# A change to a kernel

A Trainium2 kernel in Tile. Each change is traced through the code before it is run; then its result is given, and at the end why.

## The inputs

From the reference program:

~~~python
D_MODEL = 2048
BATCH = 1
SEQ = 256
DEPTH = 1
HEAD_DIM = 64
FOX_HEADS = D_MODEL // (2 * HEAD_DIM)
SWA_Q_HEADS = D_MODEL // (2 * HEAD_DIM)
SWA_KV_HEADS = SWA_Q_HEADS // 4
D_MIX = (FOX_HEADS + SWA_Q_HEADS) * HEAD_DIM
WINDOW = 128
SWA_BLOCK = WINDOW
Q_BLOCK = 128
D_FF = 5632
ROPE_THETA = 10000.0
EPS = 1e-6
SPLIT_SIZES = (
    FOX_HEADS * HEAD_DIM,
    FOX_HEADS * HEAD_DIM,
    FOX_HEADS * HEAD_DIM,
    FOX_HEADS,
    SWA_Q_HEADS * HEAD_DIM,
    SWA_KV_HEADS * HEAD_DIM,
    SWA_KV_HEADS * HEAD_DIM,
)
D_IN_PROJ = sum(SPLIT_SIZES)
SPLIT_POINTS = tuple(int(v) for v in np.cumsum(SPLIT_SIZES)[:-1])
kernel_name = "hybrid_fox_swa_sink_macaron"
_drawn_inputs = setup_inputs
def setup_inputs(seed: int = 0) -> dict:
    key = jax.random.key(seed)
    ks = jax.random.split(key, 24)
    f32 = jnp.float32
    def w(k, shape, fan_in):
        return jax.random.normal(k, shape, f32) * (fan_in ** -0.5)
    def gain(k, shape):
        return 1.0 + 0.02 * jax.random.normal(k, shape, f32)
    x = jax.random.normal(ks[0], (BATCH, SEQ, D_MODEL), f32)
    positions = jnp.broadcast_to(jnp.arange(SEQ, dtype=jnp.int32), (BATCH, SEQ))
    return {
        "x": x,
        "positions": positions,
        "norm_ffn1_g": gain(ks[1], (DEPTH, D_MODEL)),
        "ffn1_w_gate": w(ks[2], (DEPTH, D_MODEL, D_FF), D_MODEL),
        "ffn1_w_up": w(ks[3], (DEPTH, D_MODEL, D_FF), D_MODEL),
        "ffn1_w_down": w(ks[4], (DEPTH, D_FF, D_MODEL), D_FF),
        "norm_mix_g": gain(ks[5], (DEPTH, D_MODEL)),
        "w_in": w(ks[6], (DEPTH, D_MODEL, D_IN_PROJ), D_MODEL),
        "b_forget": 0.1 * jax.random.normal(ks[7], (DEPTH, FOX_HEADS), f32),
        "fox_q_norm_g": gain(ks[8], (DEPTH, HEAD_DIM)),
        "fox_k_norm_g": gain(ks[9], (DEPTH, HEAD_DIM)),
        "swa_q_norm_g": gain(ks[10], (DEPTH, HEAD_DIM)),
        "swa_k_norm_g": gain(ks[11], (DEPTH, HEAD_DIM)),
        "swa_sinks": 0.5 * jax.random.normal(ks[12], (DEPTH, SWA_Q_HEADS), f32),
        "out_norm_fox_g": gain(ks[13], (DEPTH, FOX_HEADS * HEAD_DIM)),
        "out_norm_swa_g": gain(ks[14], (DEPTH, SWA_Q_HEADS * HEAD_DIM)),
        "w_out": w(ks[15], (DEPTH, D_MIX, D_MODEL), D_MIX),
        "norm_ffn2_g": gain(ks[16], (DEPTH, D_MODEL)),
        "ffn2_w_gate": w(ks[17], (DEPTH, D_MODEL, D_FF), D_MODEL),
        "ffn2_w_up": w(ks[18], (DEPTH, D_MODEL, D_FF), D_MODEL),
        "ffn2_w_down": w(ks[19], (DEPTH, D_FF, D_MODEL), D_FF),
    }
def setup_inputs(seed=0):
    import zlib
    import numpy as np
    out = dict(_drawn_inputs(seed))
    spreads = {}
    factors = {'norm_ffn1_g': 5.153,
     'b_forget': 3.38,
     'fox_q_norm_g': 8.0,
     'fox_k_norm_g': 8.0,
     'swa_q_norm_g': 5.567,
     'swa_k_norm_g': 6.031,
     'swa_sinks': 41.767,
     'out_norm_fox_g': 112.254,
     'out_norm_swa_g': 117.55,
     'norm_ffn2_g': 29.043}
    for name, (base, spread) in spreads.items():
        noise = np.random.default_rng([zlib.crc32(name.encode()), seed]).standard_normal(out[name].shape)
        drawn = base * np.exp(spread * noise) if base else spread * noise
        out[name] = __import__('jax').numpy.asarray(drawn.astype(out[name].dtype))
    for name, factor in factors.items():
        out[name] = (out[name] * factor).astype(out[name].dtype)
    return out
~~~

## The kernel

This version passes the check below. Lines that stand in the diff are not repeated here, as marked.

~~~python
from contextlib import ExitStack
import numpy as np
import concourse.bass as bass
import concourse.tile as tile
from concourse import mybir
from concourse._compat import with_exitstack
F32 = mybir.dt.float32
F32R = mybir.dt.float32r
I32 = mybir.dt.int32
AF = mybir.ActivationFunctionType
ALU = mybir.AluOpType
AX = mybir.AxisListType
P = 128
D = 2048
SEQ = 256
NT = SEQ // P
KD = D // P
FF = 5632
KF = FF // P
HD = 64
NH = 16
NKV = 4
# ... lines 23 to 33 stand in the diff
TWO_PI = 2.0 * np.pi
INV_2PI = float(np.float32(1.0 / TWO_PI))
RND = 1.5 * 2.0**23
def _short(x, bits):
    m, e = np.frexp(x)
    return float(np.ldexp(np.round(np.ldexp(m, bits)), e - bits))
P1 = _short(TWO_PI, 12)
P2 = _short(TWO_PI - P1, 12)
P3 = float(np.float32(TWO_PI - P1 - P2))
def _residue(x):
    r = x - TWO_PI * np.round(x / TWO_PI)
    a = _short(r, 12)
    return a, float(np.float32(r - a))
Q1A, Q1B = _residue(2.0**9)
Q2A, Q2B = _residue(2.0**20)
@with_exitstack
def hybrid_layer(ctx: ExitStack, tc: tile.TileContext, a: dict, out: bass.AP):
    nc = tc.nc
    keep = ctx.enter_context(tc.tile_pool(name="keep", bufs=1))
    wp = ctx.enter_context(tc.tile_pool(name="wp", bufs=2))
    ps = ctx.enter_context(tc.tile_pool(name="ps", bufs=2, space=bass.MemoryType.PSUM))
    def acc_tile():
        return ps.tile([P, 2, 512], F32, tag="acc", name="acc", bufs=2)
    def small_ps():
        return ps.tile([P, 512], F32, tag="sm", name="sm", bufs=4)
    def weights(src, n):
        m = n // 2
        with tc.high_priority():
            raw = wp.tile([P, 2048], F32, tag="raw", name="raw", bufs=3)
            nc.sync.dma_start(raw[:, :n], src)
            parts = []
            for i in range(2):
                r = raw[:, i * m : (i + 1) * m]
                hi = wp.tile([P, 1024], F32R, tag="whi", name="whi", bufs=3)
                lo = wp.tile([P, 1024], F32R, tag="wlo", name="wlo", bufs=3)
                nc.scalar.copy(hi[:, :m], r)
                nc.vector.tensor_tensor(
                    out=lo[:, :m], in0=r, in1=hi[:, :m].bitcast(F32), op=ALU.subtract
                )
                parts.append((hi, lo))
        return parts
# ... lines 75 to 87 stand in the diff
        halves = [half_u(0), half_u(1)]
# ... lines 89 to 96 stand in the diff
        nc.vector.tensor_scalar(
            out=t.bitcast(I32), in0=x.bitcast(I32), scalar1=1, scalar2=None,
            op0=ALU.logical_shift_right,
        )
        nc.vector.tensor_scalar(
            out=y.bitcast(I32), in0=t.bitcast(I32), scalar1=-1.0, scalar2=float(0x5F3759DF),
            op0=ALU.mult, op1=ALU.add,
        )
        for _ in range(3):
            nc.vector.tensor_tensor(out=t, in0=y, in1=y, op=ALU.mult)
            nc.vector.tensor_tensor(out=t, in0=t, in1=xh, op=ALU.mult)
            nc.vector.scalar_tensor_tensor(
# ... lines 109 to 190 stand in the diff
            for k in range(4):
                kk = kg * 4 + k
                hi, lo = parts[k // 2]
                m = slice((k % 2) * width, (k % 2 + 1) * width)
                sk = src(kt0 + kk)
                for t in range(NT):
                    ts_ = slice(t * P, (t + 1) * P)
                    mm3(
                        acc[:, t, :width],
                        sk[:, 0, ts_], sk[:, 1, ts_], hi[:, m], lo[:, m],
                        start=first and kk == 0, stop=last and kk == nk - 1,
# ... lines 202 to 243 stand in the diff
        pf = ap_.tile([P, NT], F32, name="pf")
        nc.vector.tensor_copy(pf, pos)
        ang = ap_.tile([P, NT, 32], F32, name="ang")
        invf = cst[:, C_INVF : C_INVF + 32]
        for t in range(NT):
            nc.vector.tensor_scalar_mul(ang[:, t, :], invf, pf[:, t : t + 1])
        ang = ang.rearrange("p t j -> p (t j)")
        part = ap_.tile([P, 3, n2], F32, tag="sq", name="part")
        cnt = ap_.tile([P, 2, n2], F32, tag="qr", name="cnt")
        tmp = ap_.tile([P, 3, n2], F32, tag="qp", name="tmp")
        def rounded(dst, src, magic, scale=1.0):
            nc.vector.tensor_scalar(out=dst, in0=src, scalar1=scale, scalar2=magic, op0=ALU.mult, op1=ALU.add)
            nc.vector.tensor_scalar(out=dst, in0=dst, scalar1=-magic, scalar2=None, op0=ALU.add)
        def reduced(x, k):
            rounded(k, x, RND, INV_2PI)
            for c in (P1, P2, P3):
                nc.vector.scalar_tensor_tensor(out=x, in0=k, scalar=-c, in1=x, op0=ALU.mult, op1=ALU.add)
        rounded(tmp[:, 0, :], ang, RND * 2.0**20)
        rounded(tmp[:, 1, :], ang, RND * 2.0**9)
        nc.vector.tensor_tensor(out=part[:, 0, :], in0=ang, in1=tmp[:, 1, :], op=ALU.subtract)
        nc.vector.tensor_tensor(out=tmp[:, 1, :], in0=tmp[:, 1, :], in1=tmp[:, 0, :], op=ALU.subtract)
        nc.vector.tensor_scalar_mul(cnt[:, 0, :], tmp[:, 1, :], 2.0**-9)
        nc.vector.tensor_scalar_mul(cnt[:, 1, :], tmp[:, 0, :], 2.0**-20)
        nc.vector.tensor_scalar_mul(part[:, 1, :], cnt[:, 0, :], Q1A)
        nc.vector.tensor_scalar_mul(part[:, 2, :], cnt[:, 1, :], Q2A)
        reduced(part, tmp)
        red = part[:, 0, :]
        for i in (1, 2):
            nc.vector.tensor_tensor(out=red, in0=red, in1=part[:, i, :], op=ALU.add)
        for i, q in ((0, Q1B), (1, Q2B)):
            nc.vector.scalar_tensor_tensor(
                out=red, in0=cnt[:, i, :], scalar=q, in1=red, op0=ALU.mult, op1=ALU.add
            )
        reduced(red, tmp[:, 0, :])
        pi_in = 3.1415925
        nc.vector.tensor_scalar(out=red, in0=red, scalar1=pi_in, scalar2=-pi_in, op0=ALU.min, op1=ALU.max)
        nc.vector.scalar_tensor_tensor(
            out=part[:, 1, :], in0=red, scalar=-1.0, in1=red, op0=ALU.mult, op1=ALU.max
        )
        nc.vector.tensor_scalar(
            out=part[:, 1, :], in0=part[:, 1, :], scalar1=-1.0, scalar2=float(np.pi / 2), op0=ALU.mult, op1=ALU.add
        )
        trig = ap_.tile([P, 2, NT, 32], F32, name="trig")
        nc.scalar.activation(trig.rearrange("p s t j -> p s (t j)"), part[:, 0:2, :], AF.Sin)
        sin_, cos_ = trig[:, 0], trig[:, 1]
        def rope_tables(name, gcol):
            g = vec[:, gcol : gcol + HD]
            ga = g[:, 0:32].unsqueeze(1).broadcast_to([P, NT, 32])
            gb = g[:, 32:64].unsqueeze(1).broadcast_to([P, NT, 32])
            tb = ap_.tile([P, 4, NT, 32], F32, name=name)
            for i, (x, y) in enumerate(((cos_, ga), (sin_, gb), (cos_, gb), (sin_, ga))):
                nc.vector.tensor_tensor(out=tb[:, i], in0=x, in1=y, op=ALU.mult)
            return tb
        tq = rope_tables("tq", V_SQ)
# ... lines 298 to 309 stand in the diff
            for j in range(4):
                scores(j, 0, b0[:, j * P : (j + 1) * P])
            nc.vector.tensor_tensor(
                out=s0, in0=b0.rearrange("p (j k) -> p j k", j=4),
                in1=m_caus.unsqueeze(1).broadcast_to([P, 4, P]), op=ALU.add,
            )
            for jj in range(2):
                b1 = small_ps()
                for j in range(2):
                    scores(2 * jj + j, 1, b1[:, j * SEQ : (j + 1) * SEQ])
                nc.vector.tensor_tensor(
                    out=s1_[:, 2 * jj : 2 * jj + 2, :], in0=b1.rearrange("p (j k) -> p j k", j=2),
                    in1=mask.unsqueeze(1).broadcast_to([P, 2, SEQ]), op=ALU.add,
                )
            nm = ap_.tile([P, 2, 4], F32, tag="nm", name="nm", bufs=3)
            for i, s in ((0, s0), (1, s1_)):
                nc.vector.tensor_reduce(out=nm[:, i, :], in_=s, axis=AX.X, op=ALU.max, negate=True)
            den = ap_.tile([P, 2, 4], F32, tag="den", name="den", bufs=3)
            if nsk is not None:
                nb = nsk.unsqueeze(1).broadcast_to([P, 2, 4])
                nc.vector.tensor_tensor(out=nm, in0=nm, in1=nb, op=ALU.min)
            for i, s in ((0, s0), (1, s1_)):
                for j in range(4):
                    nc.scalar.activation(
                        s[:, j, :], s[:, j, :], AF.Exp, bias=nm[:, i, j : j + 1],
                        accum_out=den[:, i, j : j + 1],
                    )
            if nsk is not None:
                es = ap_.tile([P, 2, 4], F32, tag="es", name="es", bufs=3)
                nc.vector.tensor_tensor(out=es, in0=nm, in1=nb, op=ALU.subtract)
                nc.scalar.activation(es, es, AF.Exp)
# ... lines 341 to 366 stand in the diff
            token_major(acc, um, 0, KD, lambda kg: a["ws"][c, kg], width=SWC)
            for t in range(NT):
                nc.scalar.mul(prs[:, t, c * SWC : (c + 1) * SWC], acc[:, t, :SWC], rm[:, t : t + 1])
        z = ap_.tile([P, NT, NH], F32, name="z")
        za = ap_.tile([P, NT, NH], F32, name="za")
        nc.vector.tensor_tensor(
            out=z, in0=prs[:, :, 0:NH], in1=vec[:, V_BF : V_BF + NH].unsqueeze(1).broadcast_to([P, NT, NH]), op=ALU.add
        )
        nc.vector.scalar_tensor_tensor(out=za, in0=z, scalar=-1.0, in1=z, op0=ALU.mult, op1=ALU.min)
        nc.scalar.activation(za, za, AF.Exp)
        nc.vector.tensor_scalar_add(za, za, 1.0)
        nc.scalar.activation(za, za, AF.Ln)
        nc.vector.scalar_tensor_tensor(out=z, in0=z, scalar=0.0, in1=za, op0=ALU.min, op1=ALU.subtract)
        cf = ap_.tile([P, NT, NH], F32, name="cf")
        pc = small_ps()
        nc.tensor.matmul(pc[:, 0:NH], lhsT=tri, rhs=z[:, 0, :], start=True, stop=True)
        nc.tensor.matmul(pc[:, NH : 2 * NH], lhsT=ones, rhs=z[:, 0, :], start=True, stop=False)
        nc.tensor.matmul(pc[:, NH : 2 * NH], lhsT=tri, rhs=z[:, 1, :], start=False, stop=True)
        nc.vector.tensor_copy(cf.rearrange("p t j -> p (t j)"), pc[:, 0 : 2 * NH])
        nqk = NH + NKV
        ssw = ap_.tile([P, NT, nqk], F32, name="ssw")
        for t in range(NT):
            sq = ap_.tile([P, nqk * HD], F32, tag="sq", name="sq", bufs=1)
            nc.scalar.activation(sq, prs[:, t, NH : NH + nqk * HD], AF.Square)
            nc.vector.tensor_reduce(
                out=ssw[:, t, :], in_=sq.rearrange("p (j e) -> p j e", e=HD), axis=AX.X, op=ALU.add
            )
        rw = mean_rsqrt(ap_, ssw.rearrange("p t j -> p (t j)"), NT * nqk, HD, "rw")
        rw = rw.rearrange("p (t j) -> p t j", t=NT)
        nc.vector.tensor_scalar_mul(rw[:, :, 0:NH], rw[:, :, 0:NH], HD**-0.5)
        qkT = ap_.tile([P, 16, SEQ], F32, tag="aT", name="qkT")
        qT, kz = qkT[:, 0:8, :], qkT[:, 8 : 8 + NKV, :]
        nc.gpsimd.memset(kz, 0.0)
        for t in range(NT):
            qr = ap_.tile([P, nqk, HD], F32, tag="qr", name="qr")
            qp = ap_.tile([P, nqk // 2, P], F32, tag="qp", name="qp")
            tr = ap_.tile([P, NH, 32], F32, tag="sq", name="tr")
            pq = prs[:, t, NH : NH + nqk * HD].rearrange("p (j e) -> p j e", e=HD)
            for j0, nj, tb in ((0, NH, tq), (NH, NKV, tk)):
                js = slice(j0, j0 + nj)
                x1, x2 = pq[:, js, 0:32], pq[:, js, 32:64]
                tab = [tb[:, i, t].unsqueeze(1).broadcast_to([P, nj, 32]) for i in range(4)]
                for es_, xa, ta, xb, tb_, op in (
                    (slice(0, 32), x1, tab[0], x2, tab[1], ALU.subtract),
                    (slice(32, 64), x2, tab[2], x1, tab[3], ALU.add),
                ):
                    o_ = qr[:, js, es_]
                    w_ = tr[:, 0:nj, :]
                    nc.vector.tensor_tensor(out=o_, in0=xa, in1=ta, op=ALU.mult)
                    nc.vector.tensor_tensor(out=w_, in0=xb, in1=tb_, op=ALU.mult)
                    nc.vector.tensor_tensor(out=o_, in0=o_, in1=w_, op=op)
            rb_ = rw[:, t, :].unsqueeze(2).broadcast_to([P, nqk, HD])
            for aa in range(2):
                js = slice(aa * 8, aa * 8 + 8)
                nc.vector.tensor_tensor(
                    out=qp[:, aa * 4 : aa * 4 + 4, :].rearrange("p g (b e) -> p b g e", b=2),
                    in0=qr[:, js, :].rearrange("p (b g) e -> p b g e", b=2),
                    in1=rb_[:, js, :].rearrange("p (b g) e -> p b g e", b=2), op=ALU.mult,
                )
            nc.vector.tensor_tensor(
                out=qp[:, 8:10, :].rearrange("p a (b e) -> p (a b) e", b=2),
                in0=qr[:, NH:nqk, :], in1=rb_[:, NH:nqk, :], op=ALU.mult,
            )
            ts_ = slice(t * P, (t + 1) * P)
            for aa in range(2):
                bt = small_ps()
                for g in range(4):
                    nc.tensor.transpose(bt[:, g * P : (g + 1) * P], qp[:, aa * 4 + g, :], ident)
                nc.scalar.copy(qT[:, aa * 4 : aa * 4 + 4, ts_], bt.rearrange("p (g k) -> p g k", g=4))
            bt = small_ps()
            for aa in range(2):
                nc.tensor.transpose(bt[:, aa * P : (aa + 1) * P], qp[:, 8 + aa, :], ident)
# ... lines 439 to 445 stand in the diff
            def sc(j, blk, o_):
                nk = SEQ if blk else P
                nc.tensor.matmul(
# ... lines 449 to 463 stand in the diff
            for i in range(2):
                acc = acc_tile()
                token_major(acc, um, 0, KD, lambda kg: a["wf"][hf, i, kg])
                pr = ap_.tile([P, NT, 512], F32, tag="pr", name="pr", bufs=2)
                for t in range(NT):
                    nc.scalar.mul(pr[:, t, :], acc[:, t, :], rm[:, t : t + 1])
                ssf = ap_.tile([P, NT, 8], F32, tag="ssf", name="ssf", bufs=2)
                for t in range(NT):
                    sq = ap_.tile([P, 512], F32, tag="sq", name="sq")
                    nc.scalar.activation(sq, pr[:, t, :], AF.Square)
                    nc.vector.tensor_reduce(
                        out=ssf[:, t, :], in_=sq.rearrange("p (j e) -> p j e", e=HD), axis=AX.X, op=ALU.add
                    )
                rf = mean_rsqrt(ap_, ssf.rearrange("p t j -> p (t j)"), NT * 8, HD, "rf")
                if i == 0:
                    nc.vector.tensor_scalar_mul(rf, rf, HD**-0.5)
                rf = rf.rearrange("p (t j) -> p t j", t=NT)
                qa = ap_.tile([P, NT, 8, HD + 2], F32, tag=("qr", "qp")[i], name="qa")
                for t in range(NT):
                    nc.vector.tensor_tensor(
                        out=qa[:, t, :, 0:HD], in0=pr[:, t, :].rearrange("p (j e) -> p j e", e=HD),
                        in1=rf[:, t, :].unsqueeze(2).broadcast_to([P, 8, HD]), op=ALU.mult,
                    )
                nc.gpsimd.memset(qa[:, :, :, HD + 1 - i : HD + 2 - i], -1.0 if i == 0 else 1.0)
                nc.vector.tensor_copy(
                    qa[:, :, :, HD + i : HD + i + 1].rearrange("p t j o -> p t (j o)"),
                    cf[:, :, hf * 8 : hf * 8 + 8],
                )
                gcol = (V_FQ, V_FK)[i]
                for t in range(NT):
                    for jj in range(2):
                        bt = small_ps()
                        for j in range(4):
                            nc.tensor.transpose(
                                bt[0 : HD + 2, j * P : (j + 1) * P], qa[:, t, jj * 4 + j, :], ident
                            )
                        nc.scalar.mul(
                            aug[:, i, jj * 4 : jj * 4 + 4, t * P : (t + 1) * P],
                            bt[0 : HD + 2, :].rearrange("p (j k) -> p j k", j=4),
                            vec[0 : HD + 2, gcol : gcol + 1],
                        )
            acc = acc_tile()
            token_major(acc, um, 0, KD, lambda kg: a["wf"][hf, 2, kg])
# ... lines 507 to 512 stand in the diff
                        o_, lhsT=aug[:, 0, jj * 4 + j, blk * P : (blk + 1) * P], rhs=aug[:, 1, jj * 4 + j, 0:nk],
# ... lines 514 to 584 stand in the diff
    for col, g in (
        (V_G1, norm_ffn1_g), (V_GM, norm_mix_g), (V_G2, norm_ffn2_g), (V_GF, out_norm_fox_g), (V_GS, out_norm_swa_g),
    ):
        n = g.shape[1] // P
        vec[:, col : col + n] = g[0].reshape(n, P).T
    vec[:, V_BF : V_BF + NH] = b_forget[0]
    vec[:, V_SINK : V_SINK + NH] = swa_sinks[0]
    vec[:, V_SQ : V_SQ + HD] = swa_q_norm_g[0]
    vec[:, V_SK : V_SK + HD] = swa_k_norm_g[0]
    vec[:HD, V_FQ] = fox_q_norm_g[0]
    vec[:HD, V_FK] = fox_k_norm_g[0]
    vec[HD : HD + 2, V_FQ : V_FK + 1] = 1.0
    d["vec"] = vec
    cst = np.zeros((P, C_END), f32)
    i, j = np.arange(P)[:, None], np.arange(P)[None, :]
# ... lines 600 to 607 stand in the diff
def kernel(**inputs):
    import concourse.bacc as bacc
    from concourse.bass_utils import run_bass_kernel_spmd
    arrays = _arrays(**{k: np.asarray(v) for k, v in inputs.items()})
    nc = bacc.Bacc("TRN2", target_bir_lowering=False, num_devices=1)
    aps = {
# ... lines 614 to 621 stand in the diff
~~~

## The check

Each version is built for the chip and then run in the instruction-level simulator with its race detector on. The run must end, and the outputs must be finite and agree with the reference within bounds. A version can fail by a data race, a semaphore race, a deadlock, NaN or inf, wrong values, a read of memory that it has not written, or a refusal by the build. The simulator fills memory that was never written with NaN and refuses most reads of bytes that still belong to an earlier tile. Tile gives a tile its slot at its first write; tiles of one tag take their slots in the order in which the code first writes them, while other ready work may be reordered; a deadlock over slots is found when the kernel is built.

## Change 1, to the kernel above

~~~diff
--- before.py
+++ after.py
@@ -23,11 +23,11 @@
 EPS = 1e-6
 NSW = 16 + NH * HD + 2 * NKV * HD
 SWC = NSW // 4
-CW_A = 256
-NCH_A = FF // CW_A
+CW = 256
+NCH = FF // CW
 NEG = -3.0e38
-C_ID, C_ONE, C_TRI, C_PREV, C_CAUS, C_INVF = 0, 128, 256, 384, 512, 640
-C_END = 672
+C_ID, C_ONE, C_TRI, C_MSK, C_INVF = 0, 128, 256, 384, 896
+C_END = 928
 V_G1, V_GM, V_G2, V_GF, V_GS = 0, 16, 32, 48, 56
 V_BF, V_SINK, V_SQ, V_SK, V_FQ, V_FK = 64, 80, 96, 160, 224, 225
 V_END = 226
@@ -75,13 +75,14 @@
     cst = keep.tile([P, C_END], F32, name="cst")
     vec = keep.tile([P, V_END], F32, name="vec")
     pos = keep.tile([P, NT], I32, name="pos")
-    h = keep.tile([P, NT, D], F32, name="h")
+    h = keep.tile([P, KD, SEQ], F32, name="h")
     ident = cst[:, C_ID : C_ID + P]
     ones = cst[:, C_ONE : C_ONE + P]
     tri = cst[:, C_TRI : C_TRI + P]
-    m_prev = cst[:, C_PREV : C_PREV + P]
-    m_caus = cst[:, C_CAUS : C_CAUS + P]
-    nc.sync.dma_start(vec, a["vec"])
+    m_swa = cst[:, C_MSK : C_MSK + SEQ]
+    m_fox = cst[:, C_MSK + SEQ : C_MSK + 2 * SEQ]
+    m_caus = m_fox[:, P:SEQ]
+    nc.scalar.dma_start(vec, a["vec"])
     def half_u(i):
         return keep.tile([P, 8, 2, SEQ], F32R, tag="u%d" % i, name="u%d" % i, bufs=1)
     def new_u():
@@ -89,8 +90,8 @@
         return lambda k: halves[k // 8][:, k % 8]
     def tiles_of(t):
         return lambda k: t[:, k]
-    def rsqrt(pool, x, n, tag):
-        y = pool.tile([P, n], F32, tag=tag + "y", name=tag + "y")
+    def rsqrt(pool, x, n, tag, ytag):
+        y = pool.tile([P, n], F32, tag=ytag + "y", name=ytag + "y")
         t = pool.tile([P, n], F32, tag=tag + "t", name=tag + "t")
         xh = pool.tile([P, n], F32, tag=tag + "h", name=tag + "h")
         nc.vector.tensor_scalar_mul(xh, x, -0.5)
@@ -109,82 +110,97 @@
                 out=y, in0=t, scalar=1.5, in1=y, op0=ALU.add, op1=ALU.mult
             )
         return y
-    def mean_rsqrt(pool, ssq, n, width, tag):
+    def mean_rsqrt(pool, ssq, n, width, tag, ytag=None):
         x = pool.tile([P, n], F32, tag=tag + "x", name=tag + "x")
         nc.vector.tensor_scalar(
             out=x, in0=ssq, scalar1=1.0 / width, scalar2=EPS, op0=ALU.mult, op1=ALU.add
         )
-        return rsqrt(pool, x, n, tag)
+        return rsqrt(pool, x, n, tag, ytag or tag)
     def split_scaled(dst, src, gain):
         nc.scalar.mul(dst[:, 0, :], src, gain)
         nc.vector.scalar_tensor_tensor(
             out=dst[:, 1, :], in0=src, scalar=gain, in1=dst[:, 0, :].bitcast(F32),
             op0=ALU.mult, op1=ALU.subtract,
         )
-    def transposed_parts(dst, k0, nk, src, gcol):
-        for kk in range(0, nk, 2):
-            pt = small_ps()
-            for j in range(2):
-                for t in range(NT):
-                    nc.tensor.transpose(
-                        pt[:, j * SEQ + t * P : j * SEQ + (t + 1) * P],
-                        src[:, t, (kk + j) * P : (kk + j + 1) * P],
-                        ident,
-                    )
-            for j in range(2):
-                split_scaled(
-                    dst(k0 + kk + j), pt[:, j * SEQ : (j + 1) * SEQ], vec[:, gcol + kk + j : gcol + kk + j + 1]
+    def add_squares(ssq, src, first):
+        if first:
+            nc.scalar.activation(ssq, src, AF.Square)
+            return
+        sq = sp.tile([P, 2, SEQ], F32, tag="sqh", name="sqh", bufs=2)
+        nc.scalar.activation(sq, src, AF.Square)
+        nc.gpsimd.tensor_tensor(out=ssq, in0=ssq, in1=sq, op=ALU.add)
+    def rstd_rows(ssq, width, tag):
+        pb = small_ps()
+        for i in range(2):
+            nc.tensor.matmul(pb[:, :SEQ], lhsT=ones, rhs=ssq[:, i, :], start=(i == 0), stop=(i == 1))
+        return mean_rsqrt(sp, pb[:, :SEQ], SEQ, width, "rows", tag)
+    def rstd_tokens(ssq, width, tag):
+        pb = small_ps()
+        for t in range(NT):
+            for i in range(2):
+                nc.tensor.matmul(
+                    pb[:, t : t + 1], lhsT=ssq[:, i, t * P : (t + 1) * P], rhs=ones[:, 0:1],
+                    start=(i == 0), stop=(i == 1),
                 )
-    def sums_of_squares(pool, ssq, col, src, n):
-        junk = pool.tile([P, 1024], F32, tag="junk", name="junk", bufs=1)
-        nc.scalar.activation(junk[:, :n], src, AF.Square, accum_out=ssq[:, col : col + 1])
-    def rows_of(pool, r):
-        pb = small_ps()
-        dg = pool.tile([P, NT, P], F32, tag="dg", name="dg", bufs=1)
-        for t in range(NT):
-            nc.vector.tensor_scalar_mul(dg[:, t, :], ident, r[:, t : t + 1])
-            nc.tensor.matmul(pb[:, t * P : (t + 1) * P], lhsT=ones, rhs=dg[:, t, :], start=True, stop=True)
-        rb = pool.tile([P, SEQ], F32, tag="rb", name="rb", bufs=1)
-        nc.scalar.copy(rb, pb[:, :SEQ])
-        return rb
+        return mean_rsqrt(sp, pb[:, :NT], NT, width, tag, tag)
     def mm3(o, shi, slo, mhi, mlo, start, stop):
         nc.tensor.matmul(o, lhsT=shi, rhs=mhi, start=start, stop=False)
         nc.tensor.matmul(o, lhsT=shi, rhs=mlo, start=False, stop=False)
         nc.tensor.matmul(o, lhsT=slo, rhs=mhi, start=False, stop=stop)
-    def gate_up(pool, u, rb, hT, wg, wu):
-        for c in range(NCH_A):
+    def column_major(acc, w, u, k0, k, last):
+        hi, lo = w
+        for j in range(2):
+            s = slice(k0 * CW + j * P, k0 * CW + (j + 1) * P)
+            nc.tensor.matmul(acc[:, j, :], lhsT=hi[:, s], rhs=u(k), start=(k == 0), stop=False)
+            nc.tensor.matmul(
+                acc[:, j, 0:SEQ], lhsT=lo[:, s], rhs=u(k)[:, 0, :], start=False, stop=(k == last - 1)
+            )
+    def columns(acc, src, nk, u):
+        for b in range(0, nk, 8):
+            n = min(8, nk - b)
+            parts = weights(src[:, b * CW : (b + n) * CW], n * CW)
+            for k in range(n):
+                column_major(acc, parts[k // 4], u, k % 4, b + k, nk)
+    def halves_sum(pool, acc, tag):
+        t = pool.tile([P, 2, SEQ], F32, tag=tag, name=tag, bufs=1 if tag == "tu" else 2)
+        nc.scalar.copy(t, acc[:, :, SEQ:])
+        nc.vector.tensor_tensor(out=t, in0=acc[:, :, 0:SEQ], in1=t, op=ALU.add)
+        return t
+    def gated(pool, acc, rb, hT, c):
+        rbb = rb.unsqueeze(1).broadcast_to([P, 2, SEQ])
+        v = {}
+        for nm in ("g", "u"):
+            v[nm] = halves_sum(pool, acc[nm], "t" + nm)
+            nc.vector.tensor_tensor(out=v[nm], in0=v[nm], in1=rbb, op=ALU.mult)
+        nc.scalar.activation(v["g"], v["g"], AF.Silu)
+        nc.vector.tensor_tensor(out=v["u"], in0=v["u"], in1=v["g"], op=ALU.mult)
+        hs = hT[:, 2 * c : 2 * c + 2, :, :]
+        nc.scalar.copy(hs[:, :, 0, :], v["u"])
+        nc.vector.tensor_tensor(
+            out=hs[:, :, 1, :], in0=v["u"], in1=hs[:, :, 0, :].bitcast(F32), op=ALU.subtract
+        )
+    def gate_up(pool, u, rb, hT, wg, wu, c0=0):
+        for c in range(c0, NCH):
             acc = {}
             for nm, w in (("g", wg), ("u", wu)):
                 acc[nm] = acc_tile()
-                for kh in range(2):
-                    parts = weights(w[c, kh], 8 * CW_A)
-                    for k in range(8):
-                        kk = kh * 8 + k
-                        hi, lo = parts[k // 4]
-                        for j in range(2):
-                            s = slice((k % 4) * CW_A + j * P, (k % 4) * CW_A + (j + 1) * P)
-                            nc.tensor.matmul(
-                                acc[nm][:, j, :], lhsT=hi[:, s], rhs=u(kk), start=(kk == 0), stop=False,
-                            )
-                            nc.tensor.matmul(
-                                acc[nm][:, j, 0:SEQ], lhsT=lo[:, s], rhs=u(kk)[:, 0, :],
-                                start=False, stop=(kk == KD - 1),
-                            )
-            rbb = rb.unsqueeze(1).broadcast_to([P, 2, SEQ])
-            v = {}
-            for nm in ("g", "u"):
-                t = pool.tile([P, 2, SEQ], F32, tag="t" + nm, name="t" + nm, bufs=1)
-                nc.scalar.copy(t, acc[nm][:, :, SEQ:])
-                nc.vector.tensor_tensor(out=t, in0=acc[nm][:, :, 0:SEQ], in1=t, op=ALU.add)
-                nc.vector.tensor_tensor(out=t, in0=t, in1=rbb, op=ALU.mult)
-                v[nm] = t
-            nc.scalar.activation(v["g"], v["g"], AF.Silu)
-            nc.vector.tensor_tensor(out=v["u"], in0=v["u"], in1=v["g"], op=ALU.mult)
-            hs = hT[:, 2 * c : 2 * c + 2, :, :]
-            nc.scalar.copy(hs[:, :, 0, :], v["u"])
-            nc.vector.tensor_tensor(
-                out=hs[:, :, 1, :], in0=v["u"], in1=hs[:, :, 0, :].bitcast(F32), op=ALU.subtract
-            )
+                columns(acc[nm], w[c], KD, u)
+            gated(pool, acc, rb, hT, c)
+    def down(pool, hT, w, done):
+        for c in range(KD // 2):
+            acc = acc_tile()
+            columns(acc, w[c], KF, tiles_of(hT))
+            t = halves_sum(pool, acc, "tg")
+            hc = h[:, 2 * c : 2 * c + 2, :]
+            nc.vector.scalar_tensor_tensor(out=hc, in0=t, scalar=0.5, in1=hc, op0=ALU.mult, op1=ALU.add)
+            done(c, hc)
+    def into(u, ssq, gcol):
+        def done(c, hc):
+            for i in range(2):
+                k = 2 * c + i
+                split_scaled(u(k), h[:, k, :], vec[:, gcol + k : gcol + k + 1])
+            add_squares(ssq, hc, c == 0)
+        return done
     def token_major(acc, src, kt0, nk, w_of, first=True, last=True, width=512):
         for kg in range(nk // 4):
             parts = weights(w_of(kg), 4 * width)
@@ -202,42 +218,41 @@
                     )
     sp = ctx.enter_context(tc.tile_pool(name="sp", bufs=1))
     u1 = new_u()
+    ss1 = sp.tile([P, 2, SEQ], F32, tag="ss", name="ss1")
     with tc.tile_pool(name="f1", bufs=1) as fp:
         hT = fp.tile([P, KF, 2, SEQ], F32R, name="hT1")
-        for q in range(8):
-            xq = fp.tile([P, 2, SEQ], F32, tag="xq", name="xq", bufs=4)
-            nc.sync.dma_start(xq, a["xT"][:, 2 * q : 2 * q + 2, :])
-            for i in range(2):
-                k = 2 * q + i
-                split_scaled(u1(k), xq[:, i, :], vec[:, V_G1 + k : V_G1 + k + 1])
-        nc.scalar.dma_start(h, a["x"])
+        take = into(u1, ss1, V_G1)
+        acc = {"g": acc_tile(), "u": acc_tile()}
+        raw, hi, lo = {}, {}, {}
+        for c in range(8):
+            with tc.high_priority():
+                nc.sync.dma_start(h[:, 2 * c : 2 * c + 2, :], a["xT"][:, 2 * c : 2 * c + 2, :])
+                take(c, h[:, 2 * c : 2 * c + 2, :])
+            for nm in ("g", "u"):
+                with tc.high_priority():
+                    if c % 4 == 0:
+                        raw[nm] = wp.tile([P, 2048], F32, tag="raw", name="raw", bufs=3)
+                    if c % 2 == 0:
+                        hi[nm] = wp.tile([P, 1024], F32R, tag="whi", name="whi", bufs=3)
+                        lo[nm] = wp.tile([P, 1024], F32R, tag="wlo", name="wlo", bufs=3)
+                    r = raw[nm][:, c % 4 * 512 : c % 4 * 512 + 512]
+                    s = slice(c % 2 * 512, c % 2 * 512 + 512)
+                    nc.sync.dma_start(r, a["w%s1" % nm][0][:, c * 512 : (c + 1) * 512])
+                    nc.scalar.copy(hi[nm][:, s], r)
+                    nc.vector.tensor_tensor(
+                        out=lo[nm][:, s], in0=r, in1=hi[nm][:, s].bitcast(F32), op=ALU.subtract
+                    )
+                for k in range(2):
+                    column_major(acc[nm], (hi[nm], lo[nm]), u1, c % 2 * 2 + k, 2 * c + k, KD)
         nc.scalar.dma_start(cst, a["cst"])
         nc.scalar.dma_start(pos, a["pos"])
-        ss1 = sp.tile([P, NT * 2], F32, name="ss1")
-        for t in range(NT):
-            for q in range(2):
-                sums_of_squares(sp, ss1, t * 2 + q, h[:, t, q * 1024 : (q + 1) * 1024], 1024)
-        s1 = sp.tile([P, NT], F32, name="s1")
-        nc.vector.tensor_reduce(out=s1, in_=ss1.rearrange("p (t q) -> p t q", q=2), axis=AX.X, op=ALU.add)
-        rb1 = rows_of(sp, mean_rsqrt(sp, s1, NT, D, "r1"))
-        gate_up(sp, u1, rb1, hT, a["wg1"], a["wu1"])
+        rb1 = rstd_rows(ss1, D, "rb")
+        gated(fp, acc, rb1, hT, 0)
+        gate_up(fp, u1, rb1, hT, a["wg1"], a["wu1"], 1)
         um = new_u()
-        ssm = sp.tile([P, NT, 4], F32, name="ssm")
-        for c in range(4):
-            acc = acc_tile()
-            token_major(acc, tiles_of(hT), 0, KF, lambda kg: a["wd1"][c, kg])
-            cs = slice(c * 512, (c + 1) * 512)
-            for t in range(NT):
-                nc.vector.scalar_tensor_tensor(
-                    out=h[:, t, cs], in0=acc[:, t, :], scalar=0.5, in1=h[:, t, cs],
-                    op0=ALU.mult, op1=ALU.add,
-                )
-            transposed_parts(um, 4 * c, 4, h[:, :, cs], V_GM + 4 * c)
-            for t in range(NT):
-                sums_of_squares(sp, ssm[:, t, :], c, h[:, t, cs], 512)
-    sm = sp.tile([P, NT], F32, name="sm_")
-    nc.vector.tensor_reduce(out=sm, in_=ssm, axis=AX.X, op=ALU.add)
-    rm = mean_rsqrt(sp, sm, NT, D, "rm")
+        ssm = sp.tile([P, 2, SEQ], F32, tag="ss", name="ssm")
+        down(fp, hT, a["wd1"], into(um, ssm, V_GM))
+    rm = rstd_tokens(ssm, D, "rm")
     with tc.tile_pool(name="mix", bufs=1) as mp:
         ap_ = mp
         n2 = NT * 32
@@ -298,12 +313,7 @@
         tk = rope_tables("tk", V_SK)
         nsink = ap_.tile([P, NH], F32, name="nsink")
         nc.vector.tensor_scalar_mul(nsink, vec[:, V_SINK : V_SINK + NH], -1.0)
-        msk = ap_.tile([P, 2, 2, P], F32, name="msk")
-        nc.vector.memset(msk[:, 1, 0, :], 0.0)
-        nc.vector.tensor_copy(msk[:, 0, 0, :], m_prev)
-        for i in range(2):
-            nc.vector.tensor_copy(msk[:, i, 1, :], m_caus)
-        def softmax_pv(scores, mask, vals, obank, ocol, nsk=None):
+        def softmax_pv(scores, mask, vals, dst, nsk=None):
             s0 = ap_.tile([P, 4, P], F32, tag="s0", name="s0", bufs=2)
             s1_ = ap_.tile([P, 4, SEQ], F32, tag="s1", name="s1", bufs=2)
             b0 = small_ps()
@@ -341,26 +351,25 @@
                 nc.vector.tensor_tensor(out=den, in0=den, in1=es, op=ALU.add)
             rd = ap_.tile([P, 2, 4], F32, tag="rd", name="rd", bufs=3)
             nc.vector.reciprocal(rd, den)
-            p0 = ap_.tile([P, 4, P], F32, tag="p0", name="p0", bufs=1)
-            p1 = ap_.tile([P, 2, 4, P], F32, tag="p1", name="p1", bufs=1)
-            for dst, src in (
-                (p0, s0), (p1[:, 0], s1_[:, :, 0:P]), (p1[:, 1], s1_[:, :, P:SEQ]),
+            for i, s in ((0, s0), (1, s1_)):
+                for j in range(4):
+                    nc.vector.tensor_scalar_mul(s[:, j, :], s[:, j, :], rd[:, i, j : j + 1])
+            p0 = ap_.tile([P, 4, SEQ], F32, tag="p0", name="p0", bufs=1)
+            p1 = ap_.tile([P, 4, P], F32, tag="p1", name="p1", bufs=1)
+            for to, src in (
+                (p0[:, :, 0:P], s0), (p0[:, :, P:SEQ], s1_[:, :, 0:P]), (p1, s1_[:, :, P:SEQ]),
             ):
                 bt = small_ps()
                 for j in range(4):
                     nc.tensor.transpose(bt[:, j * P : (j + 1) * P], src[:, j, :], ident)
-                nc.scalar.copy(dst, bt.rearrange("p (j k) -> p j k", j=4))
+                nc.scalar.copy(to, bt.rearrange("p (j k) -> p j k", j=4))
             bo = small_ps()
-            bov = bo.rearrange("p (t j e) -> p t j e", t=2, j=4)
             for j in range(4):
-                nc.tensor.matmul(bov[:, 0, j, :], lhsT=p0[:, j, :], rhs=vals(0, j), start=True, stop=True)
-                nc.tensor.matmul(bov[:, 1, j, :], lhsT=p1[:, 0, j, :], rhs=vals(0, j), start=True, stop=False)
-                nc.tensor.matmul(bov[:, 1, j, :], lhsT=p1[:, 1, j, :], rhs=vals(1, j), start=False, stop=True)
-            for t in range(NT):
-                nc.vector.tensor_tensor(
-                    out=obank[:, t, ocol : ocol + 4 * HD].rearrange("p (j e) -> p j e", j=4),
-                    in0=bov[:, t], in1=rd[:, t, :].unsqueeze(2).broadcast_to([P, 4, HD]), op=ALU.mult,
-                )
+                rows = slice(j % 2 * HD, j % 2 * HD + HD)
+                c0 = j // 2 * SEQ
+                nc.tensor.matmul(bo[rows, c0 : c0 + SEQ], lhsT=vals(0, j), rhs=p0[:, j, :], start=True, stop=False)
+                nc.tensor.matmul(bo[rows, c0 + P : c0 + SEQ], lhsT=vals(1, j), rhs=p1[:, j, :], start=False, stop=True)
+            nc.scalar.copy(dst, bo.rearrange("p (a t) -> p a t", a=2))
         prs = ap_.tile([P, NT, NSW], F32, tag="prs", name="prs")
         for c in range(4):
             acc = acc_tile()
@@ -439,7 +448,8 @@
             for aa in range(2):
                 nc.vector.tensor_copy(kz[0:HD, 2 * aa, ts_], bt[0:HD, aa * P : (aa + 1) * P])
                 nc.vector.tensor_copy(kz[HD:P, 2 * aa + 1, ts_], bt[HD:P, aa * P : (aa + 1) * P])
-        osw = ap_.tile([P, NT, NH * HD], F32, name="osw")
+        osw = ap_.tile([P, 8, SEQ], F32, name="osw")
+        sss = ap_.tile([P, 2, SEQ], F32, name="sss")
         v0 = NH + nqk * HD
         for kv in range(NKV):
             aa, half = kv // 2, kv % 2
@@ -449,15 +459,13 @@
                     o_, lhsT=qT[:, aa * 4 + j, blk * P : (blk + 1) * P], rhs=kz[:, kv, 0:nk], start=True, stop=True
                 )
             softmax_pv(
-                sc, msk[:, 0].rearrange("p a b -> p (a b)"),
+                sc, m_swa,
                 lambda kb, j: prs[:, kb, v0 + kv * HD : v0 + (kv + 1) * HD],
-                osw, kv * 4 * HD, nsink[:, kv * 4 : kv * 4 + 4],
+                osw[:, 2 * kv : 2 * kv + 2, :], nsink[:, kv * 4 : kv * 4 + 4],
             )
-        sss = ap_.tile([P, NT], F32, name="sss")
-        for t in range(NT):
-            sums_of_squares(sp, sss, t, osw[:, t, :], 1024)
-        rs = mean_rsqrt(ap_, sss, NT, NH * HD, "rs")
-        ofx = ap_.tile([P, NT, NH * HD], F32, name="ofx")
+            add_squares(sss, osw[:, 2 * kv : 2 * kv + 2, :], kv == 0)
+        ofx = ap_.tile([P, 8, SEQ], F32, name="ofx")
+        ssx = ap_.tile([P, 2, SEQ], F32, name="ssx")
         vf = ap_.tile([P, 2, NT, 512], F32, tag="prs", name="vf")
         for hf in range(2):
             aug = ap_.tile([HD + 2, 2, 8, SEQ], F32, tag="aT", name="aug")
@@ -507,6 +515,7 @@
             for t in range(NT):
                 nc.scalar.mul(vf[:, hf, t, :], acc[:, t, :], rm[:, t : t + 1])
             for jj in range(2):
+                k0 = hf * 4 + jj * 2
                 def sc(j, blk, o_):
                     nk = SEQ if blk else P
                     nc.tensor.matmul(
@@ -514,71 +523,57 @@
                         start=True, stop=True,
                     )
                 softmax_pv(
-                    sc, msk[:, 1].rearrange("p a b -> p (a b)"),
+                    sc, m_fox,
                     lambda kb, j: vf[:, hf, kb, (jj * 4 + j) * HD : (jj * 4 + j + 1) * HD],
-                    ofx, (hf * 8 + jj * 4) * HD,
+                    ofx[:, k0 : k0 + 2, :],
                 )
+                add_squares(ssx, ofx[:, k0 : k0 + 2, :], k0 == 0)
+        def gained(dst, src, gcol):
+            for k in range(8):
+                split_scaled(dst[:, k], src[:, k, :], vec[:, gcol + k : gcol + k + 1])
         oTs = half_u(0)
-        for q in range(4):
-            transposed_parts(tiles_of(oTs), 2 * q, 2, osw[:, :, q * 256 : (q + 1) * 256], V_GS + 2 * q)
+        gained(oTs, osw, V_GS)
+        rs = rstd_rows(sss, NH * HD, "rs")
         oTf = ap_.tile([P, 8, 2, SEQ], F32R, tag="aT", name="oTf")
-        for q in range(4):
-            transposed_parts(tiles_of(oTf), 2 * q, 2, ofx[:, :, q * 256 : (q + 1) * 256], V_GF + 2 * q)
-        ssx = ap_.tile([P, NT], F32, name="ssx")
-        for t in range(NT):
-            sums_of_squares(sp, ssx, t, ofx[:, t, :], 1024)
-        rx = mean_rsqrt(ap_, ssx, NT, NH * HD, "rx")
+        gained(oTf, ofx, V_GF)
+        rx = rstd_rows(ssx, NH * HD, "rx")
         u2 = new_u()
-        ss2 = sp.tile([P, NT, 4], F32, name="ss2")
+        ss2 = sp.tile([P, 2, SEQ], F32, tag="ss", name="ss2")
+        take = into(u2, ss2, V_G2)
         for half, oT, r in ((1, oTs, rs), (0, oTf, rx)):
-            for c in range(4):
+            rr = r.unsqueeze(1).broadcast_to([P, 2, SEQ])
+            for c in range(8):
                 acc = acc_tile()
-                token_major(acc, tiles_of(oT), 0, 8, lambda kg: a["wo"][half, c, kg])
-                cs = slice(c * 512, (c + 1) * 512)
-                for t in range(NT):
-                    nc.vector.scalar_tensor_tensor(
-                        out=h[:, t, cs], in0=acc[:, t, :], scalar=r[:, t : t + 1], in1=h[:, t, cs],
-                        op0=ALU.mult, op1=ALU.add,
-                    )
+                columns(acc, a["wo"][half, c], 8, tiles_of(oT))
+                t = halves_sum(ap_, acc, "pr")
+                hc = h[:, 2 * c : 2 * c + 2, :]
+                nc.vector.tensor_tensor(out=t, in0=t, in1=rr, op=ALU.mult)
+                nc.vector.tensor_tensor(out=hc, in0=hc, in1=t, op=ALU.add)
                 if half == 0:
-                    transposed_parts(u2, 4 * c, 4, h[:, :, cs], V_G2 + 4 * c)
-                    for t in range(NT):
-                        sums_of_squares(sp, ss2[:, t, :], c, h[:, t, cs], 512)
-    s2 = sp.tile([P, NT], F32, name="s2")
-    nc.vector.tensor_reduce(out=s2, in_=ss2, axis=AX.X, op=ALU.add)
-    rb2 = rows_of(sp, mean_rsqrt(sp, s2, NT, D, "r2"))
+                    take(c, hc)
+    rb2 = rstd_rows(ss2, D, "rb")
     with tc.tile_pool(name="f2", bufs=1) as fp:
         hT = fp.tile([P, KF, 2, SEQ], F32R, name="hT2")
-        gate_up(sp, u2, rb2, hT, a["wg2"], a["wu2"])
-        for c in range(4):
-            acc = acc_tile()
-            token_major(acc, tiles_of(hT), 0, KF, lambda kg: a["wd2"][c, kg])
-            cs = slice(c * 512, (c + 1) * 512)
-            for t in range(NT):
-                nc.vector.scalar_tensor_tensor(
-                    out=h[:, t, cs], in0=acc[:, t, :], scalar=0.5, in1=h[:, t, cs],
-                    op0=ALU.mult, op1=ALU.add,
-                )
-                nc.scalar.dma_start(out[t * P : (t + 1) * P, cs], h[:, t, cs])
+        gate_up(fp, u2, rb2, hT, a["wg2"], a["wu2"])
+        yT = out.rearrange("(k p) t -> p k t", p=P)
+        down(fp, hT, a["wd2"], lambda c, hc: nc.scalar.dma_start(yT[:, 2 * c : 2 * c + 2, :], hc))
 def _arrays(x, positions, norm_ffn1_g, ffn1_w_gate, ffn1_w_up, ffn1_w_down, norm_mix_g, w_in, b_forget,
             fox_q_norm_g, fox_k_norm_g, swa_q_norm_g, swa_k_norm_g, swa_sinks, out_norm_fox_g, out_norm_swa_g,
             w_out, norm_ffn2_g, ffn2_w_gate, ffn2_w_up, ffn2_w_down):
     f32 = np.float32
     d = {}
     def cols(w):
-        return w.reshape(2, 8, P, NCH_A, CW_A).transpose(3, 0, 2, 1, 4).reshape(NCH_A, 2, P, 8 * CW_A)
-    def rows(w):
-        return w.reshape(11, 4, P, 4, 512).transpose(3, 0, 2, 1, 4).reshape(4, 11, P, 4 * 512)
-    d["wg1"], d["wu1"], d["wd1"] = cols(ffn1_w_gate[0]), cols(ffn1_w_up[0]), rows(ffn1_w_down[0])
-    d["wg2"], d["wu2"], d["wd2"] = cols(ffn2_w_gate[0]), cols(ffn2_w_up[0]), rows(ffn2_w_down[0])
+        n, m = w.shape
+        return w.reshape(n // P, P, m // CW, CW).transpose(2, 1, 0, 3).reshape(m // CW, P, n // P * CW)
+    d["wg1"], d["wu1"], d["wd1"] = cols(ffn1_w_gate[0]), cols(ffn1_w_up[0]), cols(ffn1_w_down[0])
+    d["wg2"], d["wu2"], d["wd2"] = cols(ffn2_w_gate[0]), cols(ffn2_w_up[0]), cols(ffn2_w_down[0])
     w = w_in[0]
     nf = NH * HD
     d["ws"] = w[:, 3 * nf :].reshape(4, 4, P, 4, SWC).transpose(3, 0, 2, 1, 4).reshape(4, 4, P, 4 * SWC)
     d["wf"] = (
         w[:, : 3 * nf].reshape(4, 4, P, 3, 2, 512).transpose(4, 3, 0, 2, 1, 5).reshape(2, 3, 4, P, 4 * 512)
     )
-    d["wo"] = w_out[0].reshape(2, 2, 4, P, 4, 512).transpose(0, 4, 1, 3, 2, 5).reshape(2, 4, 2, P, 4 * 512)
-    d["x"] = x[0].reshape(NT, P, D).transpose(1, 0, 2)
+    d["wo"] = np.stack([cols(w_out[0][:nf]), cols(w_out[0][nf:])])
     d["xT"] = x[0].T.reshape(KD, P, SEQ).transpose(1, 0, 2)
     d["pos"] = positions[0].reshape(NT, P).T
     vec = np.zeros((P, V_END), f32)
@@ -600,8 +595,9 @@
     cst[:, C_ID : C_ID + P] = i == j
     cst[:, C_ONE : C_ONE + P] = 1.0
     cst[:, C_TRI : C_TRI + P] = i <= j
-    cst[:, C_PREV : C_PREV + P] = np.where(j > i, 0.0, NEG)
-    cst[:, C_CAUS : C_CAUS + P] = np.where(j <= i, 0.0, NEG)
+    cst[:, C_MSK : C_MSK + P] = np.where(j > i, 0.0, NEG)
+    for m in (C_MSK + P, C_MSK + 3 * P):
+        cst[:, m : m + P] = np.where(j <= i, 0.0, NEG)
     cst[:, C_INVF : C_INVF + 32] = (10000.0 ** (-np.arange(0, HD, 2, dtype=np.float64) / HD)).astype(f32)
     d["cst"] = cst
     return {k: np.ascontiguousarray(v) for k, v in d.items()}
@@ -614,8 +610,8 @@
         k: nc.dram_tensor("in_" + k, v.shape, mybir.dt.from_np(v.dtype), kind="ExternalInput").ap()
         for k, v in arrays.items()
     }
-    out = nc.dram_tensor("out_0", (SEQ, D), F32, kind="ExternalOutput").ap()
+    out = nc.dram_tensor("out_0", (D, SEQ), F32, kind="ExternalOutput").ap()
     with tile.TileContext(nc) as tc:
         hybrid_layer(tc, aps, out)
     r = run_bass_kernel_spmd(nc, [{"in_" + k: v for k, v in arrays.items()}], core_ids=[0])
-    return r.results[0]["out_0"].reshape(1, SEQ, D)
+    return np.ascontiguousarray(r.results[0]["out_0"].T).reshape(1, SEQ, D)
~~~

### Trace

Step 1. The hunks in order.
- Constants: `CW`, `NCH`; masks become `C_MSK` at 384, `C_INVF` at 896, `C_END` at 928.
- `h` becomes `[P, KD, SEQ]`; mask views change; `vec` loads on the scalar queue.
- `rsqrt`/`mean_rsqrt` gain `ytag`. `add_squares`, `rstd_rows`, `rstd_tokens`, `column_major`, `columns`, `halves_sum`, `gated`, `down`, `into` are new; `weights` is untouched.
- FFN1: hand-pipelined first chunk, then `gate_up` from 1, then `down`.
- Mix: `softmax_pv` normalises before the transpose and writes feature-major `osw`/`ofx`.
- Output projection and FFN2 go through `columns`; `out` is `(D, SEQ)`.
- Host arrays: `cols` packs every FFN matrix and `wo`.

Step 2. Masks. Is each view backed by the right data? The host writes previous-block at 384:512 and causal at 512:640 and 768:896; 640:768 stays 0. `m_swa` is 384:640, `m_fox` 640:896, `m_caus` 768:896. INVF 896:928 ends at `C_END`. Correct.

Step 3. First chunk. For c=0, `raw`, `hi`, `lo` are drawn for g and u. `r` is columns 0:512, holding k=0,1, and `column_major` gets k0=0,1. For c=1, `s` is 512:1024, k0=2,3, k=2,3. For c=2, fresh `hi`/`lo`; the fourth `whi` of three slots waits for g's k=0..3 matmuls, all issued earlier in the code. For c=7, `r` is 1536:2048, k0=2,3, k=14,15, and the stop fires at 15. Two `acc` tiles of two banks each plus four `sm` banks make 8. `start` falls only on k=0, on a whole bank per j, and the lo matmul adds on columns 0:256. No slot cycle appears.

Step 4. Row statistics. `rstd_rows` adds two matmuls into 256 columns and VectorE reads one PSUM input. `ones` comes from the `cst` DMA traced before it. In `rstd_tokens`, t=1's start clears bits, not data, as the Trainium skill's PSUM page states; t=0's sum was already finished at its i=1 matmul, so it survives. The GpSimd add in `add_squares` touches only SBUF. ss1, ssm and ss2 share one slot, and each is consumed by its rstd call before the next is first written in code order.

Step 5. Space in FFN1, in bytes. keep: 3712+928+32+16384+32768 = 53824. wp: 24576+12288+12288 = 49152. sp: ss 2048, sqh 4096, rows 3072, three y tiles 3072, rm 128 = 12416. f1: hT 90112, tg 4096, tu 2048 = 96256. The total is 211648, against about 208 KiB: it fits by about 1,200. The mix pool may use about 97,400. Its large tags (sq/qr/qp 15360, s0/s1 12288, p0/p1 6144, prs 12416, aT 16384, pr 8192, osw/sss/ofx/ssx 20480) give 91264, and the tables and small tiles about 4900 more, near 96100. Also inside, though narrowly.

Step 6. `columns` in gate_up. nk=16: b=0 and 8, n=8. `weights(..., 2048)` has `m = n // 2` = 1024, so `hi[:, :m]` fills 0:1024 and each part holds four k-tiles of 256. `parts[k // 4]` with k0=`k % 4` reads slices up to 1024. Sound for b=0 and b=8. The output projection has nk=8, the same case.

Step 7. `columns` in `down`. nk=KF=44, so `range(0, 44, 8)` gives b=0,8,16,24,32,40. The first five have n=8 and behave as in step 6. At b=40, `n = min(8, nk - b)` = 4. `weights(src[:, 10240:11264], 1024)` sets m=512. `nc.scalar.copy(hi[:, :m], r)` writes only 0:512 of each part: part 0 holds k-tiles 40,41 and part 1 holds 42,43.

Step 8. Does the reader follow that layout? `parts[k // 4]` for k=0..3 is always `parts[0]`, and `u, k % 4` gives k0=0..3. k=0 reads 0:128 and 128:256; k=1 reads 256:512. k=2 reads `hi[:, 512:640]` and `hi[:, 640:768]`; k=3 reads 768:1024. Nothing writes 512:1024 of this `whi`/`wlo` tile: both parts fill only `:m`. `parts[1]` is never read by these matmuls. The source holds the right 1024 columns (11264 = 44*256), so the fault is in the split, not the host packing.

Step 9. What lies in those bytes? The `whi` slots rotate over three buffers, and the preceding tiles (b=32 and before) filled all 1024 columns. Columns 512:1024 therefore still carry an earlier tile's weights. The simulator refuses such a read. It is met at the first `down` call, c=0, fifth step of the 8-wide groups past, b=40, k=2, on every schedule.

Step 10. Remaining places. In `softmax_pv`, head j goes to rows `j % 2 * 64` and columns `j // 2 * 256`, matching feature k=2kv+j//2. j=2's start clears the bits of rows 0:64 after j=0 has finished accumulating. `p0` holds keys of block 0 for all 256 queries and `p1` keys of block 1 for queries 128:256; the second matmul adds to columns c0+128:c0+256. `rd` is applied per query before the transpose. Consistent.

Step 11. `oTs` takes tag u0 after `um`'s projections; `u2` is first written in the half==0 pass, after the oTs columns. `wo[0]` is the fox half, paired with `oTf`. The output view maps `(k p) t` to `h` and the host transposes it back. No second fault.

Step 12. Weighing. The only finding is the 4-wide tail in `down`: k-tiles 42 and 43 take weights from an unwritten half of the part tile. It is certain and comes before the mix and FFN2. If the read were let through, the values would be wrong, but the refusal of stale bytes comes first. The forecast is a read of memory still holding another tile's data.

Verdict before the run: it reads memory that it has not written, or goes out of bounds (chance of passing: 3 in 100).

### Result

The version read memory that it had not written, or went out of bounds.

~~~text
RuntimeError: Attempt to read data for sbuf tensor whi_4411 (id: 538) accessed memory that's potentially conflicting with
  - whi_4331 (line 67, id: 530)
~~~

## Trying a fix

Step 8 found it. If ids count tiles, `whi_4411` (id 538) is `parts[0]` of the b=40 call, and `whi_4331` (id 530) is the slot's previous tile, `parts[1]` at b=24. `columns` must take its divisor from `n // 2`; `weights` also serves `token_major`.

~~~diff
--- before.py
+++ after.py
@@ -161,5 +161,5 @@
             parts = weights(src[:, b * CW : (b + n) * CW], n * CW)
             for k in range(n):
-                column_major(acc, parts[k // 4], u, k % 4, b + k, nk)
+                column_major(acc, parts[k // (n // 2)], u, k % (n // 2), b + k, nk)
     def halves_sum(pool, acc, tag):
         t = pool.tile([P, 2, SEQ], F32, tag=tag, name=tag, bufs=1 if tag == "tu" else 2)
~~~

With n=8 the divisor stays 4, so nothing changes there. With n=4 it is 2: k=0,1 read part 0 and k=2,3 read part 1, all within the written columns 0:512, and k-tiles 40 to 43 meet their own weights. No tile or byte is added. The remaining risk is a second fault in the mix, the output projection or FFN2, none of which the failed run is known to have reached. Chance of passing: 87 in 100.

The patched version passed the check.

The run confirms the cause, within the check; the patched version was not run on a chip. The patch cures the fault: all four tail k-tiles now meet their own weights, no instruction is added or moved in the code, and no part of the change is given up. The message does not say how ids are counted, so matching id 538 to `parts[0]` stays conditional, as the try words it. No other printed call needs mending: `columns` otherwise gets 16 or 8 k-tiles, and an odd group does not occur.

## Why change 1 failed

The rule is in the code: a reader of `weights` must pick its part and offset by the same `m = n // 2` that cut the load. `parts[k // 4]` with `k % 4` follows it only when a group has eight k-tiles.

Before the change, `gate_up` always loaded eight, and `token_major` picks `parts[k // 2]`, which follows the halving at any width.

By the code, a chip would multiply k-tiles 42 and 43 by leftover weights and return wrong values (not run).

The trace in hindsight. The forecast was right, by the real cause. Steps 7 and 8 decided it, and both hold: the cut at 512 against a reader that expects 1024 columns in `parts[0]`. Step 9 foresaw the refusal over bytes of an earlier `whi`; the message names such a tile but gives no loop index, so that the refused read was the one at k=2 is likely, not shown.

The step 5 totals recount to 211648, under about 208 KiB, and to 91264 plus about 4900, near 96100, under about 97,400. The patched version settles that the space, the masks, the feature-major softmax and the slot order of u0 hold in the check, since the patch changes none of them.

To carry over. When a caller with a new tile count reuses a helper that splits its load by a fraction of the size, run the last, shorter group and compare the columns written in each part with the part and offset the reader computes.
